# A change to a kernel

A Trainium2 kernel in raw Bass. Each change is traced through the code before it is run; then its result is given, and at the end why.

## The inputs

From the reference program:

~~~python
D_MODEL = 1024
BATCH = 1
SEQ = 256
DEPTH = 2
CHUNK = 64
Q_BLOCK = 128
RMS_EPS = 1e-6
FOX_HEADS = 4
FOX_HEAD_DIM = 64
DSA_HEADS = 4
DSA_HEAD_DIM = 64
DSA_KV_RANK = 128
IDX_HEADS = 8
IDX_HEAD_DIM = 32
IDX_TOPK = 256
RWKV_HEADS = 8
RWKV_HEAD_DIM = 64
RWKV_W_LORA = 64
RWKV_A_LORA = 64
RWKV_V_LORA = 32
RWKV_G_LORA = 128
RWKV_LN_EPS = 64e-5
FOX_W = FOX_HEADS * FOX_HEAD_DIM
DSA_W = DSA_HEADS * DSA_HEAD_DIM
RWKV_W = RWKV_HEADS * RWKV_HEAD_DIM
N_BRANCH = 3
GATE_W = N_BRANCH * D_MODEL
D_FF_DENSE = 2816
N_EXPERTS = 8
TOP_K_EXPERTS = 2
D_FF_EXPERT = 3584
FOX_COLS = (FOX_W, FOX_W, FOX_W, FOX_HEADS)
DSA_COLS = (DSA_W, DSA_KV_RANK, IDX_HEADS * IDX_HEAD_DIM, IDX_HEAD_DIM, IDX_HEADS)
RWKV_COLS = (RWKV_W, RWKV_W, RWKV_W, RWKV_W_LORA, RWKV_A_LORA, RWKV_G_LORA)
FOX_IN = sum(FOX_COLS)
DSA_IN = sum(DSA_COLS)
RWKV_IN = sum(RWKV_COLS)
D_IN = FOX_IN + DSA_IN + RWKV_IN + GATE_W
kernel_name = "hybrid_fox_dsa_rwkv7_moe_trunk"
~~~

The reference program's inputs, by name, type and shape:

~~~text
x: float32 [1, 256, 1024]
w_in: float32 [2, 1024, 6316]
b_gate: float32 [2, 3072]
g_mix: float32 [2, 1024]
fox_f_bias: float32 [2, 4]
dsa_kv_norm: float32 [2, 128]
dsa_w_uk: float32 [2, 4, 64, 128]
dsa_w_uv: float32 [2, 4, 128, 64]
rwkv_mu: float32 [2, 1792]
rwkv_w0: float32 [2, 512]
rwkv_w_up: float32 [2, 64, 512]
rwkv_a0: float32 [2, 512]
rwkv_a_up: float32 [2, 64, 512]
rwkv_g_up: float32 [2, 128, 512]
rwkv_k_k: float32 [2, 512]
rwkv_k_a: float32 [2, 512]
rwkv_r_k: float32 [2, 8, 64]
rwkv_ln_g: float32 [2, 512]
rwkv_ln_b: float32 [2, 512]
vres_down: float32 [1, 1024, 32]
vres_mu: float32 [1, 32]
vres_up: float32 [1, 32, 512]
vres_v0: float32 [1, 512]
p_fox: float32 [2, 256, 1024]
p_dsa: float32 [2, 256, 1024]
p_rwkv: float32 [2, 512, 1024]
w_out: float32 [2, 1024, 1024]
g_ffn: float32 [2, 1024]
ffn_w_gate: float32 [1, 1024, 2816]
ffn_w_up: float32 [1, 1024, 2816]
ffn_w_down: float32 [1, 2816, 1024]
router_w: float32 [1, 1024, 8]
router_b: float32 [1, 8]
moe_w_gate: float32 [1, 8, 1024, 3584]
moe_w_up: float32 [1, 8, 1024, 3584]
moe_w_down: float32 [1, 8, 3584, 1024]
g_final: float32 [1024]
~~~

## The kernel

This version passes the check below. Parts that the changes do not touch are left out, as marked.

~~~python
from contextlib import ExitStack
import concourse.bass as bass
from concourse import mybir
F32 = mybir.dt.float32
I32 = mybir.dt.int32
ALU = mybir.AluOpType
ACT = mybir.ActivationFunctionType
AX = mybir.AxisListType.X
PE_ENGINE = mybir.EngineType.PE
P = 128
D = 1024
KD = D // P
T = 256
NT = T // P
# ... lines 15 to 31 left out
NE = 8
FFE = 3584
NIT = 10
NPOS = 2 * NIT
LN_EPS = 64e-5
DECAY = 0.6065306597126334
NEG = -1e30
SLOT = KD * 512
CAP = 96
SCAP = 64
NG = CAP // 32
GROUPS = (NG, SCAP // 32)
NSLOT = sum(GROUPS)
NMAIN = NE // 2
# ... lines 46 to 52 stand in the diff
    with ctx:
        base = (nc.sbuf_base + 63) // 64 * 64
        end = nc.sbuf_usable_end
        cursor = [base]
        def place(name, shape, at=None, dt=F32):
# ... lines 58 to 60 left out
            if at is None:
                at = cursor[0]
                cursor[0] = (at + n + 31) // 32 * 32
            assert at + n <= end, (name, at + n, end)
            return nc.alloc_sbuf_tensor_at(name, shape, dt, offset=at)
        def overlay(at, limit, items):
            made = {}
            for name, shape in items:
# ... lines 69 to 75 left out
        ident = place("ident", [P, P])
# ... lines 77 to 88 left out
        iota = place("iota", [P, P])
        tab = place("tab", [1, NPOS + 2], dt=I32)
# ... lines 91 to 122 left out
        sq = place("sq", [P, KD, T])
        ring0 = cursor[0]
        NS, NSE = 3, 8
        slots = [place(f"slot{i}", [P, SLOT], ring0 + i * SLOT * 4) for i in range(NSE)]
# ... lines 127 to 152 left out
        aa, kk, kp, bb = (R2[n] for n in ("aa", "kk", "kp", "bb"))
# ... lines 154 to 186 left out
        xt = place("xt", [P, NT, D], r1)
# ... lines 188 to 190 left out
        E = overlay(moe0, end, [("ht", [P, NT, D]), ("xg", [P, NG, KD, 32]), ("Ys", [P, NG, 256]),
# ... lines 192 to 200 left out
        (ht, xg, Ys, SpT, Sl, Sp, lg, mr, sl, eqr, csr, nr, gt, ex, pos) = (E[n] for n in (
            "ht", "xg", "Ys", "SpT", "Sl", "Sp", "lg", "mr", "sl", "eqr", "csr", "nr", "gt", "ex", "pos"))
# ... lines 203 to 205 left out
        (tot, ekey, rank, small, place2, over, extra, cb, first, capx, count) = (E[n] for n in (
            "tot", "ekey", "rank", "small", "place2", "over", "extra", "cb", "first", "capx", "count"))
        eid, base, posI, gateI = (E[n] for n in ("eid", "base", "posI", "gateI"))
        F = overlay(lora0, lora1, [("gs", [P, NG, 512]), ("av", [P, NG, 512])])
        gs, av = F["gs"], F["av"]
        aT = place("aT", [P, NG, 16, 32], sq0)
        banks = [ctx.enter_context(nc.psum_tensor(f"bank{i}", [P, 512], F32)) for i in range(8)]
        def sem(name):
            return ctx.enter_context(nc.semaphore(name))
        S = {n: sem(n) for n in (
            "consts", "rows_in", "gmix_in", "gmix", "tok_std", "tok_inv", "diag", "x_in", "smallw_in", "vecs", "sq_ready", "std_ready", "h_ready",
            "x_ready", "squares", "added", "fox_z", "fox_e", "fox_l", "fox_F", "max_ready", "exp_ready", "p_ready",
            "css", "cstd", "cn_ready", "sel_ready", "shift_ready", "k_ready", "tanh_ready", "masks", "amasks", "w_zero",
            "cum_ready", "ksq", "kinv", "kk_ready", "rk_ready", "exps_ready", "ar_ready", "ginv",
            "v_ready", "lo_ready", "t_first", "ti_ready", "t_copied", "x_copied", "gn_ready", "gsq", "gstd", "o_ready", "merged",
# ... lines 221 to 226 left out
        slot_full = [sem(f"slot_full{i}") for i in range(NSE)]
        bank_full = [sem(f"bank_full{i}") for i in range(8)]
        bank_done = [sem(f"bank_done{i}") for i in range(8)]
        def need(eng, name, value):
            assert value > 0
            eng.wait_ge(S[name], value)
        def stepper(eng, name):
            n = [0]
            def step(ins):
                ins.then_inc(S[name], 1)
                n[0] += 1
# ... lines 238 to 266 left out
        loads = [0] * NSE
        load_at = {}
        def open_slot(pe, name):
# ... lines 270 to 273 left out
            pe.wait_ge(slot_full[s], 16 * loads[s])
# ... lines 275 to 279 left out
        def ring_at(n):
            return (n + NS) % NSE
        w_in = a["w_in"]
        def c3(t, k, n):
            return t[:, 0:k * n].rearrange("p (k n) -> p k n", k=k)
        def v2(bank):
            return bank[:, :].rearrange("p (m t) -> p m t", m=2)
# ... lines 287 to 294 left out
        def _(pe):
# ... lines 296 to 322 left out
            def token_sums(b, src, ks, first, last):
                for k in ks:
                    for tt in range(NT):
                        ins = mm(b[:, tt:tt + 1], src[:, k, tt * P:(tt + 1) * P], ones[:, 0:1],
                                 start=first and k == ks[0] and tt == 0, stop=last and k == ks[-1],
                                 skip_group_check=True)
# ... lines 329 to 364 left out
            for l in range(DEPTH):
# ... lines 366 to 475 left out
                half = {}
# ... lines 477 to 658 left out
                def filler():
                    nm, src, off, g, j = fill.pop(0)
                    n = f"{l}{nm}{g}"
                    if nm == "pd" and g == 0 and j == 0:
                        pe.wait_ge(slot_full[load_at[L + "pa"][0]], 16 * load_at[L + "pa"][1])
# ... lines 664 to 691 left out
                for c in range(NC):
# ... lines 693 to 712 left out
                    if c < NC - 1:
# ... lines 714 to 720 left out
                        for j in range(4):
                            for u in range(2):
                                ins = mm(bz[hs(u), j * HD:(j + 1) * HD], bt[hs(q), tt, head(u, j)],
                                         SA[hs(q), tt, col(u, j)], start=False, stop=j == 3,
                                         skip_group_check=True)
# ... lines 726 to 842 left out
                if l == 0:
# ... lines 844 to 849 left out
                    def dense(i, nf, first, last):
                        sl3 = [(sturn[0] + s) % NS for s in range(3)]
                        for s, name in enumerate(("gate", "up")):
                            si = sl3[s]
                            pe.wait_ge(slot_full[si], 16 * (loads[si] + 1) + i * 16)
# ... lines 855 to 866 left out
                        si = sl3[2]
                        pe.wait_ge(slot_full[si], 16 * (loads[si] + 1) + i * 16)
                        w = c3(slots[si], nf, D)
                        for g in range(nf // 2):
                            pe.wait_ge(bank_done[2 + g], fills[2 + g] + i + 1)
                            for m in range(KD):
                                for k in range(2 * g, 2 * g + 2):
                                    ins = mm(v2(banks[4 + m // 2])[:, m % 2, :], w[:, k, m * P:(m + 1) * P],
                                             hid[:, k, :], start=first and k == 0, stop=last and k == nf - 1,
                                             skip_group_check=True)
# ... lines 877 to 879 left out
                    for bi in range(4, 8):
                        mm(banks[bi][:, 0:1], cst[:, 0:1].broadcast_to([P, P]), cst[:, 0:1],
                           start=True, stop=False, skip_group_check=True).then_inc(bank_full[bi], 1)
# ... lines 883 to 902 left out
            loop_fill["e"] = (list(fills), list(loads))
            for bi in range(8):
                pe.wait_ge(bank_done[bi], fills[bi])
            def strip(t, p):
                return t.rearrange("r (b q c) -> r q b c", q=4, c=32)[:, p]
            def gather(ng):
                for g in range(ng):
                    for tt in range(NT):
                        for p in range(4):
                            ins = mm(banks[g][32 * p:32 * p + 32, 0:256].rearrange("s (b c) -> s b c", c=32),
                                     Sl[:, tt, 32 * g:32 * g + 32], strip(ht[:, tt, :], p),
                                     start=tt == 0, stop=tt == NT - 1)
                    ins.then_inc(S["xg_full"], 1)
            def scatter(ng):
                for j in range(2):
                    for g in range(ng):
                        for p in range(4):
                            ins = mm(v2(banks[SCAT[p]])[:, j, :], Ys[32 * p:32 * p + 32, g, j * P:(j + 1) * P],
# ... lines 921 to 1004 stand in the diff
                            ins = nc.tensor.transpose(o[:, tt * P:(tt + 1) * P],
# ... lines 1006 to 1038 stand in the diff
        def _(sp):
            def vec(tile, row, ap):
                n = ap.shape[0]
                sp.dma_start(rows[row:row + n, tile, :], ap).then_inc(S["rows_in"], 16)
            def lk(ap):
                return ap.rearrange("l (k p) -> (l k) p", p=P)
            sp.dma_start(xt[:, :, :], a["x"][0].rearrange("(t p) d -> p t d", p=P)).then_inc(S["x_in"], 16)
            sp.dma_start(rows[0:16, 0, :], lk(a["g_mix"])).then_inc(S["gmix_in"], 16)
            def load(name, width, views):
# ... lines 1048 to 1051 left out
                for i, (dst, src) in enumerate(views(slots[s])):
                    assert i == 0
                    sp.dma_start(dst, src).then_inc(slot_full[s], 16)
# ... lines 1055 to 1077 left out
            for l in range(DEPTH):
                L = f"{l}"
                load(L + "w0", 512, columns(l, FOX0, 512))
                if l == 0:
# ... lines 1082 to 1094 left out
                    sp.dma_start(b_rt[:, :], a["router_b"].broadcast_to([P, NE])).then_inc(S["rows_in"], 16)
# ... lines 1096 to 1101 left out
                sp.dma_start(w[:, :, 0:260], wv[:, :, FOX0 + 512:FOX0 + 772]).then_inc(slot_full[s], 16)
# ... lines 1103 to 1121 left out
                sp.dma_start(w[:, 2:4, :], a["p_dsa"][l].rearrange("(k p) n -> p k n", p=P)).then_inc(slot_full[s], 16)
                def paced(name, part, k, src, after):
# ... lines 1124 to 1128 left out
                    for i in range(4):
# ... lines 1130 to 1134 left out
                        else:
                            ins.then_inc(slot_full[s], 16)
# ... lines 1137 to 1143 left out
                if l == 0:
# ... lines 1145 to 1149 left out
                    for si, t_, src in ((0, c3(slots[sl3[0]], KD, 512), wg[:, :, 0:512]),
# ... lines 1151 to 1154 left out
                        sp.dma_start(t_, src).then_inc(slot_full[sl3[si]], 16)
                    with sp.Fori(1, DI) as i:
# ... lines 1157 to 1159 left out
                        sp.dma_start(c3(slots[sl3[0]], KD, 512), srcs[0]).then_inc(slot_full[sl3[0]], 16)
                        sp.wait_ge(bank_full[3], fl[3] + i)
                        sp.dma_start(c3(slots[sl3[1]], KD, 512), srcs[1]).then_inc(slot_full[sl3[1]], 16)
                        sp.wait_ge(S["down_done"], i)
                        sp.dma_start(c3(slots[sl3[2]], 4, D), srcs[2]).then_inc(slot_full[sl3[2]], 16)
                    c0 = DI * 512
                    sp.wait_ge(bank_full[1], fl[1] + DI)
                    sp.dma_start(c3(slots[sl3[0]], KD, 256), wg[:, :, c0:FF]).then_inc(slot_full[sl3[0]], 16)
                    sp.wait_ge(bank_full[3], fl[3] + DI)
                    sp.dma_start(c3(slots[sl3[1]], KD, 256), wu[:, :, c0:FF]).then_inc(slot_full[sl3[1]], 16)
                    sp.wait_ge(S["down_done"], DI)
                    sp.dma_start(c3(slots[sl3[2]], 2, D), wd[:, c0 // P:FF // P, :]).then_inc(slot_full[sl3[2]], 16)
# ... lines 1172 to 1177 left out
            def expert(e, free):
                n = 0
                for t_, half in ((mg, 0), (mu, 0), (mg, 1), (md, 0), (mu, 1), (md, 1)):
                    c0, width = HALVES[half]
                    nb_ = width // P
                    for q in range(4):
# ... lines 1184 to 1191 left out
                        sp.dma_start(dst, src.rearrange("o p k n -> (o p) k n")).then_inc(slot_full[ring_at(n)], 16)
                        n += 1
            need(sp, "merged", 8)
            def first_free(n):
# ... lines 1196 to 1198 left out
                if n >= NSE:
                    sp.wait_ge(S["slots_used"], n - NSE + 1)
            expert(0, first_free)
            sp.wait_ge(S["tab_ready"], 2)
            rest = sp.value_load(tab[0:1, NPOS + 1:NPOS + 2], min_val=1, max_val=NPOS - 1)
            with sp.Fori(0, rest) as i:
                e = sp.value_load(tab[0:1, bass.ds(i + 1, 1)], min_val=0, max_val=NE - 1)
                def free(n):
                    sp.wait_ge(S["slots_used"], i * NLOAD + (NLOAD + n - NSE + 1))
                expert(e, free)
            sp.dma_start(grow[:, :], a["g_final"].rearrange("(o d) -> o d", o=1).broadcast_to([P, D])).then_inc(S["g_row"], 16)
            for tt in range(NT):
                sp.wait_ge(S["out_tok"], 4 * tt + 4)
                sp.dma_start(out[0, tt * P:(tt + 1) * P, :], xt[:, tt, :]).then_inc(S["stored"], 16)
            sp.wait_ge(S["stored"], 16 * NT)
        @block.gpsimd
        def _(gp):
            count, sync = stepper(gp, "pool_step")
            def step(ins):
                count(ins)
                sync()
# ... lines 1220 to 1290 left out
            for l in range(DEPTH):
# ... lines 1292 to 1300 left out
                for lev in range(1, NLEV - 1):
                    for tt in range(NT):
# ... lines 1303 to 1308 left out
                        nc.gpsimd.tensor_tensor(Lo[:, tt, :, :], Bm[:, tt, :, :, 0, :].rearrange("p u j t -> p (u j) t"),
                                                level[:, lev:lev + 1, :].broadcast_to([P, 8, HC]),
                                                ALU.mult).then_inc(S["lo_ready"], 1)
                    if lev == 1:
                        need(gp, "lo_ready", l * (NLEV - 2) * NT + NT)
                        for q in range(2):
                            nc.gpsimd.memset(Tf[64 * q + 32:64 * q + 64, :, :, 0:32], 0.0).then_inc(S["t_copied"], 1)
                        need(gp, "t_copied", 6 * l + 2)
                need_sb(gp, f"{l}z{NLEV - 2}")
                need(gp, "lo_ready", (l + 1) * (NLEV - 2) * NT)
# ... lines 1319 to 1322 left out
                o = nsqs[l]
                for g in range(1, 3):
                    need(gp, "squares", 4 * (2 * l + 1) + g + 1)
                    if g > 1:
                        need(gp, "added", 2 * l + 1)
# ... lines 1328 to 1336 stand in the diff
            step, sync = stepper(act, "scalar_step")
            need(act, "consts", 1)
            def copy(o, i, scale=1.0):
                return A(o, i, ACT.Copy, scale=scale)
            def evac(name, o, sel=lambda b: b[:, :], scale=1.0):
                b = take(act, name)
                done(copy(o, sel(b), scale), name)
            def norm_sq(n, dst, x_part):
                for g in range(4):
                    x_part(g)
                    A(dst[:, 2 * g:2 * g + 2, :], x[:, 2 * g:2 * g + 2, :], ACT.Square,
                      scale=1 / 32).then_inc(S["squares"], 1)
# ... lines 1349 to 1362 left out
            def exps(n, l):
                for part, buf in enumerate((L0, L1b)):
                    need(act, "max_ready", 2 * n + part + 1)
                    for hh in range(4):
                        A(buf[:, hh, :], buf[:, hh, :], ACT.Exp, bias=st[:, 2 * (n % 2) + part, 1, hh:hh + 1],
                          scale=0.125, accum_out=st[:, 2 * (n % 2) + part, 2, hh:hh + 1]
                          ).then_inc(S["exp_ready"], 1)
            for l in range(DEPTH):
# ... lines 1371 to 1389 left out
                A(ccs[:, :], b[:, 0:T], ACT.Square, scale=KV ** -0.5).then_inc(S["css"], 1)
# ... lines 1391 to 1397 left out
                A(ft[:, :], ft[:, :], ACT.Exp, scale=-1.0).then_inc(S["fox_e"], 1)
# ... lines 1399 to 1475 left out
                A(em[:, :, :].rearrange("p j (c t) -> p j c t", c=NC), cumc[:, :, :, 1:], ACT.Exp,
                  scale=DECAY).then_inc(S["exps_ready"], 1)
# ... lines 1478 to 1508 left out
                for g in range(2):
                    need_sb(act, f"{l}gm{g}")
                    A(ysq[:, 2 * g:2 * g + 2, :], ym[:, 2 * g:2 * g + 2, :], ACT.Square, scale=0.125).then_inc(S["gsq"], 1)
# ... lines 1512 to 1520 left out
                if l == 0:
                    norm_std(2 * l + 1)
                    fl, _, _ = loop_fill["d"]
                    def silu(i, nf):
                        for g in range(nf // 2):
                            act.wait_ge(bank_full[g], i + (fl[g] + 1))
                            act.wait_ge(bank_done[2 + g], i + fl[2 + g])
                            A(hsig[:, 2 * g:2 * g + 2, :], v2(banks[g]), ACT.Silu).then_inc(bank_done[g], 1)
                    with act.Fori(0, DI) as i:
                        silu(i, 4)
                    silu(DI, 2)
            b = take(act, "rt")
            A(rst[:, :], b[:, 2 * NE:2 * NE + NT], ACT.Sqrt, bias=cst[:, 1:2]).then_inc(S["std_tok"], 1)
            need(act, "route", 1)
            need(act, "rs_tok", 1)
            for tt in range(NT):
                ins = A(ex[:, tt, :], lg[:, tt, :], ACT.Exp, bias=nr[:, tt:tt + 1])
                ins.then_inc(S["route_e"], 1)
# ... lines 1539 to 1578 stand in the diff
        @block.vector
        def _(dve):
            V = nc.vector
            tt_ = V.tensor_tensor
            step, sync = stepper(dve, "vector_step")
# ... lines 1584 to 1641 left out
            for l in range(DEPTH):
# ... lines 1643 to 1726 left out
                def shift(t0, t1, last=None, out=None):
# ... lines 1728 to 1730 left out
                    for t in range(t0, t1):
# ... lines 1732 to 1734 left out
                        if last and t == t1 - 1:
                            ins.then_inc(S[last], 1)
# ... lines 1737 to 1930 left out
                for g in range(4):
# ... lines 1932 to 1936 left out
                    tt_(sq[:, 2 * g:2 * g + 2, :], o, gates[:, 2 * g:2 * g + 2, :], ALU.add).then_inc(S["merged"], 1)
# ... lines 1938 to 1950 left out
                V.memset(cst[:, 6:7], 0.0).then_inc(S["x_ready"], 1)
                if l == 0:
# ... lines 1953 to 1963 left out
                    for g in range(4):
# ... lines 1965 to 1969 left out
                        tt_(o, o, v2(banks[4 + g]), ALU.add).then_inc(bank_done[4 + g], 1)
                    for g in range(4):
                        dve.wait_ge(bank_done[4 + g], fl[4 + g] + 1)
                    V.memset(cst[:, 6:7], 0.0).then_inc(S["x_ready"], 1)
# ... lines 1974 to 2025 left out
            def pick(where, ng):
                for t in range(NT):
                    ins = V.tensor_scalar(Sl[:, t, 0:32 * ng], iota[:, 0:32 * ng], where(t), None, ALU.is_equal)
                return ins
            V.memset(cst[:, 6:7], 0.0).then_inc(S["av_done"], 3)
            pick(lambda t: pos[:, t, 0:1], NG).then_inc(S["sel_item"], 1)
# ... lines 2032 to 2037 left out
            step(V.scalar_tensor_tensor(out=place2[:, :], in0=small[:, :], scalar=1.0 - 2 * NMAIN, in1=place2[:, :],
                                        op0=ALU.mult, op1=ALU.add))
            step(V.scalar_tensor_tensor(out=over[:, :], in0=small[:, :], scalar=float(CAP - SCAP), in1=over[:, :],
                                        op0=ALU.mult, op1=ALU.add))
            step(V.tensor_scalar(capx[:, :], small[:, :], float(SCAP - CAP), float(CAP), ALU.mult, ALU.add))
# ... lines 2043 to 2047 left out
            sync()
            step(V.tensor_tensor_scan(cb[:, :], extra[:, :], extra[:, :], 0.0, ALU.add, ALU.max))
            sync()
            def turn_slots(g):
                V.transpose(xg[:, g, :, :].rearrange("p k c -> p (k c)"), banks[g][:, 0:256]).then_inc(S["xg_done"], 1)
# ... lines 2053 to 2059 stand in the diff
                return t.unsqueeze(1).broadcast_to([P, NPOS, NE])
            def by_expert(t):
                return t.unsqueeze(2).broadcast_to([P, NPOS, NE])
            step(tt_(oh[:, :, :], by_expert(iota[:, 0:NPOS]), by_place(place2[:, :]), ALU.is_equal))
            step(tt_(ohx[:, :, :], by_expert(kj[:, :]), by_place(cb[:, :]), ALU.is_lt))
            sync()
            V.tensor_copy(tab[0:1, NPOS:NPOS + 2], count[:, :]).then_inc(S["tab_ready"], 1)
            step(tt_(ohf[:, :, :], by_expert(kj[:, :]), by_place(first[:, :]), ALU.is_lt))
            step(V.scalar_tensor_tensor(out=capx[:, :], in0=first[:, :], scalar=-float(CAP), in1=capx[:, :],
# ... lines 2069 to 2075 left out
            step(tt_(ohf[:, :, :], oh[:, :, :], by_place(iota[:, 0:NE]), ALU.mult))
# ... lines 2077 to 2081 left out
            V.tensor_copy(tab[0:1, 0:NPOS], eid[0:1, :]).then_inc(S["tab_ready"], 1)
            for src, dst in ((pos, posI), (gt, gateI)):
                step(tt_(pr[:, :, :, :], oh[:, :, :].unsqueeze(1).broadcast_to([P, NT, NPOS, NE]),
                         src[:, :, :].unsqueeze(2).broadcast_to([P, NT, NPOS, NE]), ALU.mult))
                sync()
                step(V.tensor_reduce(out=dst[:, :, :], in_=pr[:, :, :, :], op=ALU.add, axis=AX))
# ... lines 2088 to 2131 stand in the diff
                V.tensor_reduce(out=frs[:, t:t + 1], in_=fsq[:, t, :], op=ALU.add, axis=AX).then_inc(S["fin_sum"], 1)
                need(dve, "fin_ready", t + 1)
# ... lines 2134 to 2140 stand in the diff
        "rwkv_w0", "rwkv_w_up", "rwkv_a0", "rwkv_a_up", "rwkv_g_up", "rwkv_k_k", "rwkv_k_a", "rwkv_r_k",
        "rwkv_ln_g", "rwkv_ln_b", "vres_down", "vres_mu", "vres_up", "vres_v0", "p_fox", "p_dsa",
        "p_rwkv", "w_out", "g_ffn", "ffn_w_gate", "ffn_w_up", "ffn_w_down", "router_w", "router_b",
        "moe_w_gate", "moe_w_up", "moe_w_down", "g_final"]
def kernel(**inputs):
# ... lines 2146 to 2155 left out
    o = nc.dram_tensor("out_0", (1, T, D), F32, kind="ExternalOutput").ap()
# ... lines 2157 to 2159 left out
~~~

## The check

Each version is built for the chip and then run in the instruction-level simulator with its race detector on. The run must end, and the outputs must be finite and agree with the reference within bounds. A version can fail by a data race, a semaphore race, a deadlock, NaN or inf, wrong values, a read of memory that it has not written, or a refusal by the build. The simulator fills memory that was never written with NaN and refuses most reads of bytes that still belong to an earlier tile.

## Change 1, to the kernel above

~~~diff
--- before.py
+++ after.py
@@ -46,7 +46,7 @@
 HALVES = ((0, 512), (2048, 384))
 NLOAD = 24
 SCAT = (3, 4, 5, 7)
-FIN = (5, 3, 4, 6, 7, 0, 1, 2)
+FIN = (2, 5, 0, 1)
 NSMALL = 17
 def trunk(nc, a, out):
     ctx = ExitStack()
@@ -921,84 +921,62 @@
                                      SpT[32 * p:32 * p + 32, g, :], start=g == 0, stop=g == ng - 1)
                             if j == 1 and g == ng - 1:
                                 ins.then_inc(S["s_full"], 1)
-            pe.wait_ge(S["sel_item"], 1)
-            gather(NG)
-            item_reg = nc.alloc_registers("item", engines=[PE_ENGINE])
-            nc.regs_mov(item_reg, 0)
-            pe.br("item_loop")
-            with nc.body("item_loop", valid_engines=[PE_ENGINE]):
-                i = nc.snap(item_reg, min_val=0, max_val=NIT - 1)
-                for s, ng in enumerate(GROUPS):
-                    ahead = GROUPS[1 - s]
-                    done_half = (2 * NG * s, 2 * NG * s + ng)
-                    def slot(n):
-                        n += NLOAD * s
-                        si, r = ring_at(n), n // NSE
-                        pe.wait_ge(slot_full[si], i * 96 + 16 * (loads[si] + r + 1))
-                        return slots[si]
-                    def scatter_add():
-                        if s:
-                            pe.wait_ge(S["spt_done"], i * 3 + 3)
-                            pe.wait_ge(S["ys_act"], i * 2 + 2)
-                            pe.wait_ge(S["ys_dve"], i + 1)
-                        else:
-                            pe.wait_ge(S["spt_done"], i * 3 + 1)
-                            pe.wait_ge(S["ys_act"], i * 2 + 1)
-                        scatter(ahead)
-                    def project(full, n0, width, b0, free, between=None):
-                        for q in range(4):
-                            if q == 2 and between is not None:
-                                between()
-                            w = c3(slot(n0 + q), 2, 4 * width)
-                            for g in range(ng):
-                                if q == 0 and free is not None:
-                                    free(g)
-                                for kk in range(2):
-                                    k = 2 * q + kk
-                                    for p in range(4):
-                                        o = banks[b0 + g][32 * p:32 * p + 32, 0:width]
-                                        ins = mm(o.rearrange("s (b c) -> s b c", c=32), xg[:, g, k, :],
-                                                 strip(w[:, kk, :], p), start=k == 0, stop=k == KD - 1)
-                                if q == 3 and g < ng - 1:
-                                    ins.then_inc(S[full], 1)
-                            ins.then_inc(S["slots_used"], 1)
-                    def down(half, n0, q):
-                        nb_ = HALVES[half][1] // P
-                        w = c3(slot(n0 + q), nb_, D)
+            def item(s, i, j, last=False, hint=False):
+                ng, ahead, marked = GROUPS[s], GROUPS[1 - s], None
+                half_at = (2 * NG * s, 2 * NG * s + ng)
+                def slot(n):
+                    n += NLOAD * s
+                    si, r = ring_at(n), n // NSE
+                    pe.wait_ge(slot_full[si], i * 96 + 16 * (loads[si] + r + 1))
+                    return slots[si]
+                def added(n):
+                    pe.wait_ge(S["x_done"], i * 8 + n if s else j * 8 + (4 + n))
+                def scatter_add():
+                    if s:
+                        pe.wait_ge(S["spt_done"], i * 3 + 2)
+                        pe.wait_ge(S["ys_act"], i * 2 + 1)
+                        pe.wait_ge(S["ys_dve"], i + 1)
+                    else:
+                        pe.wait_ge(S["spt_done"], j * 3 + 3)
+                        pe.wait_ge(S["ys_act"], j * 2 + 2)
+                    scatter(ahead)
+                def project(full, n0, width, b0, free, between=None):
+                    for q in range(4):
+                        if q == 2 and between is not None:
+                            between()
+                        w = c3(slot(n0 + q), 2, 4 * width)
                         for g in range(ng):
-                            if q == 0:
-                                pe.wait_ge(S["aT_done"], i * 10 + (done_half[half] + g + 1))
-                                if half == 0 and g == 2:
-                                    pe.wait_ge(S["x_done"], i * 8 + 4)
-                            o = banks[7][:, 0:256] if g == 2 else banks[6][:, 256 * g:256 * g + 256]
-                            for b in range(nb_):
+                            if q == 0 and free is not None:
+                                free(g)
+                            for kk in range(2):
+                                k = 2 * q + kk
                                 for p in range(4):
-                                    ins = mm(o[32 * p:32 * p + 32, :], aT[:, g, nb_ * q + b, :],
-                                             w[:, b, 256 * p:256 * p + 256],
-                                             start=half == 0 and q == 0 and b == 0 and g != 1,
-                                             stop=half == 1 and q == 3 and b == nb_ - 1, skip_group_check=True)
-                            if half == 1 and q == 3 and g == 1 and ng > 2:
-                                ins.then_inc(S["d_full"], 1)
+                                    o = banks[b0 + g][32 * p:32 * p + 32, 0:width]
+                                    ins = mm(o.rearrange("s (b c) -> s b c", c=32), xg[:, g, k, :],
+                                             strip(w[:, kk, :], p), start=k == 0, stop=k == KD - 1)
+                            if q == 3 and g < ng - 1:
+                                ins.then_inc(S[full], 1)
                         ins.then_inc(S["slots_used"], 1)
-                    def gate_bank(g):
-                        pe.wait_ge(S["xg_done"], i * 5 + (NG * s + g + 1))
-                    def up_bank(g):
-                        pe.wait_ge(S["x_done"], i * 8 + (4 * s + g + 1))
-                    def gate_bank_again(g):
-                        pe.wait_ge(S["gs_done"], i * 10 + (done_half[0] + g + 1))
-                    project("gate_full", 0, 512, 0, gate_bank, scatter_add)
-                    project("up_full", 4, 512, 3, up_bank)
-                    project("gate_full", 8, 384, 0, gate_bank_again)
-                    if s:
-                        pe.wait_ge(S["tab_ready"], 2)
-                        items = pe.value_load(tab[0:1, NPOS:NPOS + 1], min_val=1, max_val=NIT - 1)
-                    for q in range(4):
-                        down(0, 12, q)
-                    project("up_full", 16, 384, 3, None)
-                    for q in range(4):
-                        down(1, 20, q)
-                        if s and q == 2:
-                            near_end = pe.mark_branch_hint_location()
+                def down(half, n0, q):
+                    nb_ = HALVES[half][1] // P
+                    w = c3(slot(n0 + q), nb_, D)
+                    for g in range(ng):
+                        if q == 0:
+                            pe.wait_ge(S["aT_done"], i * 10 + (half_at[half] + g + 1))
+                            if half == 0 and g == 2 and j is not None:
+                                added(4)
+                        apart = last or g == 2
+                        o = banks[7][:, 0:256] if apart and g else banks[6][:, 256 * g:256 * g + 256]
+                        for b in range(nb_):
+                            for p in range(4):
+                                ins = mm(o[32 * p:32 * p + 32, :], aT[:, g, nb_ * q + b, :],
+                                         w[:, b, 256 * p:256 * p + 256],
+                                         start=half == 0 and q == 0 and b == 0 and (apart or g == 0),
+                                         stop=half == 1 and q == 3 and b == nb_ - 1, skip_group_check=True)
+                        if half == 1 and q == 3 and g == 1 and ng > 2:
+                            ins.then_inc(S["d_full"], 1)
+                    ins.then_inc(S["slots_used"], 1)
+                def selection_t():
                     for g in range(ng):
                         o = banks[4][:, 0:256] if g == 2 else banks[3][:, 256 * g:256 * g + 256]
                         for tt in range(NT):
@@ -1006,33 +984,67 @@
                                                       Sp[:, tt, g, :, :].rearrange("p r c -> p (r c)"), ident[:, :])
                         if g:
                             ins.then_inc(S["spt_full"], 1)
+                def token_rows(p):
+                    for tt in range(NT):
+                        for k in range(2 * p, 2 * p + 2):
+                            mm(banks[FIN[p]][:, tt * 256 + (k % 2) * P:tt * 256 + (k % 2) * P + P],
+                               x[:, k, tt * P:(tt + 1) * P], ident[:, :], start=tt == 0 and k % 2 == 0, stop=False,
+                               skip_group_check=True)
+                def gate_bank(g):
+                    pe.wait_ge(S["xg_done"], i * 5 + (NG * s + g + 1))
+                def up_bank(g):
+                    added(g + 1)
+                def gate_bank_again(g):
+                    pe.wait_ge(S["gs_done"], i * 10 + (half_at[0] + g + 1))
+                project("gate_full", 0, 512, 0, gate_bank, None if j is None else scatter_add)
+                project("up_full", 4, 512, 3, None if j is None else up_bank)
+                project("gate_full", 8, 384, 0, gate_bank_again)
+                if last:
+                    added(4)
+                for q in range(4):
+                    down(0, 12, q)
+                    if last and q < 2:
+                        token_rows(q)
+                project("up_full", 16, 384, 3, None)
+                for q in range(4):
+                    down(1, 20, q)
+                    if last and q == 0:
+                        selection_t()
+                    if last and 0 < q < 3:
+                        token_rows(q + 1)
+                    if hint and q == 2:
+                        marked = pe.mark_branch_hint_location()
+                if not last:
+                    selection_t()
                     pe.wait_ge(S["sel_item"], i * 2 + (s + 2))
                     gather(ahead)
+                return marked
+            pe.wait_ge(S["sel_item"], 1)
+            gather(NG)
+            item(0, 0, None)
+            pe.wait_ge(S["tab_ready"], 2)
+            rounds = pe.value_load(tab[0:1, NPOS:NPOS + 1], min_val=1, max_val=NIT - 1)
+            item_reg = nc.alloc_registers("item", engines=[PE_ENGINE])
+            nc.regs_mov(item_reg, 0)
+            pe.br("item_loop")
+            with nc.body("item_loop", valid_engines=[PE_ENGINE]):
+                j = nc.snap(item_reg, min_val=0, max_val=NIT - 1)
+                item(1, j, j)
+                near_end = item(0, j + 1, j, hint=True)
                 nc.regs_alu(item_reg, item_reg, 1, op=ALU.add)
-                pe.br_lt(item_reg, items, on_true="item_loop", on_false="item_end").branch_hint(near_end)
+                pe.br_lt(item_reg, rounds, on_true="item_loop", on_false="item_end").branch_hint(near_end)
             nc.switch_bb("item_end")
-            pe.wait_ge(S["x_done"], items * 8)
-            pe.wait_ge(S["spt_done"], items * 3 + 1)
-            def token_rows(n):
-                tt, p = n // 4, n % 4
-                for k in range(2 * p, 2 * p + 2):
-                    mm(banks[FIN[n]][:, (k % 2) * P:(k % 2) * P + P], x[:, k, tt * P:(tt + 1) * P], ident[:, :],
-                       start=k % 2 == 0, stop=False, skip_group_check=True)
-            for n in range(3):
-                token_rows(n)
-            pe.wait_ge(S["ys_act"], items * 2 + 1)
-            token_rows(3)
-            pe.wait_ge(S["ys_dve"], items)
-            token_rows(4)
-            pe.wait_ge(S["xg_done"], items * 5 + 3)
-            for n in range(5, 8):
-                token_rows(n)
+            item(1, rounds, rounds, last=True)
+            pe.wait_ge(S["spt_done"], rounds * 3 + 3)
+            pe.wait_ge(S["ys_act"], rounds * 2 + 2)
+            pe.wait_ge(S["ys_dve"], rounds + 2)
             last = GROUPS[-1]
             for tt in range(NT):
                 for g in range(last):
                     for p in range(4):
-                        ins = mm(banks[FIN[4 * tt + p]][:, 0:256], SpT[32 * p:32 * p + 32, g, tt * P:(tt + 1) * P],
-                                 Ys[32 * p:32 * p + 32, g, :], start=False, stop=g == last - 1, skip_group_check=True)
+                        ins = mm(banks[FIN[p]][:, 256 * tt:256 * tt + 256],
+                                 SpT[32 * p:32 * p + 32, g, tt * P:(tt + 1) * P], Ys[32 * p:32 * p + 32, g, :],
+                                 start=False, stop=g == last - 1, skip_group_check=True)
                         if g == last - 1:
                             ins.then_inc(S["fin_full"], 1)
         @block.sync
@@ -1328,9 +1340,6 @@
                     nc.gpsimd.tensor_tensor(o[:, 0:2, :], o[:, 0:2, :], o[:, 2 * g:2 * g + 2, :],
                                             ALU.add).then_inc(S["added"], 1)
                 need(gp, "added", 2 * l + 2)
-            need(gp, "x_ready", 3)
-            nc.gpsimd.memset(Ys[:, :, :], 0.0).then_inc(S["ys_act"], 1)
-            nc.gpsimd.memset(SpT[:, :, :], 0.0).then_inc(S["spt_done"], 1)
         @block.scalar
         def _(act):
             A = nc.scalar.activation
@@ -1539,40 +1548,48 @@
             for tt in range(NT):
                 for g in range(2):
                     evac(f"ht{tt}{g}", ht[:, tt, 512 * g:512 * g + 512], scale=rst[:, tt:tt + 1])
+            def item(s, i, last=False):
+                ng = GROUPS[s]
+                def silu(half):
+                    width = HALVES[half][1]
+                    for g in range(ng):
+                        if g < ng - 1:
+                            act.wait_ge(S["gate_full"], i * 6 + (4 * s + (ng - 1) * half + g + 1))
+                        else:
+                            act.wait_ge(S["slots_used"], i * (2 * NLOAD) + (NLOAD * s + (4, 12)[half]))
+                        if half:
+                            act.wait_ge(S["av_done"], i * 10 + (NG + 2 * NG * s + g + 1))
+                        elif s:
+                            act.wait_ge(S["av_done"], i * 10 + (2 * NG + g + 1))
+                        else:
+                            act.wait_ge(S["av_done"], i * 10 + min(g + 2, NG))
+                        A(gs[:, g, 0:width], banks[g][:, 0:width], ACT.Silu).then_inc(S["gs_done"], 1)
+                silu(0)
+                silu(1)
+                act.wait_ge(S["spt_full"], i * 3 + (2 * s + 1))
+                A(SpT[:, 0:2, :], v2(banks[3]), ACT.Copy).then_inc(S["spt_done"], 1)
+                if s:
+                    act.wait_ge(S["slots_used"], i * (2 * NLOAD) + 2 * NLOAD)
+                else:
+                    act.wait_ge(S["spt_full"], i * 3 + 2)
+                    A(SpT[:, 2, :], banks[4][:, 0:256], ACT.Copy).then_inc(S["spt_done"], 1)
+                    act.wait_ge(S["d_full"], i + 1)
+                if last:
+                    A(Ys[:, 0, :], banks[6][:, 0:256], ACT.Copy).then_inc(S["ys_act"], 1)
+                else:
+                    A(Ys[:, 0:2, :], v2(banks[6]), ACT.Copy).then_inc(S["ys_act"], 1)
+            item(0, 0)
             act.wait_ge(S["tab_ready"], 2)
-            items = act.value_load(tab[0:1, NPOS:NPOS + 1], min_val=1, max_val=NIT - 1)
-            with act.Fori(0, items) as i:
-                for s, ng in enumerate(GROUPS):
-                    def silu(half):
-                        width = HALVES[half][1]
-                        for g in range(ng):
-                            if g < ng - 1:
-                                act.wait_ge(S["gate_full"], i * 6 + (4 * s + (ng - 1) * half + g + 1))
-                            else:
-                                act.wait_ge(S["slots_used"], i * (2 * NLOAD) + (NLOAD * s + (4, 12)[half]))
-                            if half:
-                                act.wait_ge(S["av_done"], i * 10 + (NG + 2 * NG * s + g + 1))
-                            elif s:
-                                act.wait_ge(S["av_done"], i * 10 + (2 * NG + g + 1))
-                            else:
-                                act.wait_ge(S["av_done"], i * 10 + min(g + 2, NG))
-                            A(gs[:, g, 0:width], banks[g][:, 0:width], ACT.Silu).then_inc(S["gs_done"], 1)
-                    silu(0)
-                    silu(1)
-                    act.wait_ge(S["spt_full"], i * 3 + (2 * s + 1))
-                    A(SpT[:, 0:2, :], v2(banks[3]), ACT.Copy).then_inc(S["spt_done"], 1)
-                    if s:
-                        act.wait_ge(S["slots_used"], i * (2 * NLOAD) + 2 * NLOAD)
-                    else:
-                        act.wait_ge(S["spt_full"], i * 3 + 2)
-                        A(SpT[:, 2, :], banks[4][:, 0:256], ACT.Copy).then_inc(S["spt_done"], 1)
-                        act.wait_ge(S["d_full"], i + 1)
-                    A(Ys[:, 0:2, :], v2(banks[6]), ACT.Copy).then_inc(S["ys_act"], 1)
+            rounds = act.value_load(tab[0:1, NPOS:NPOS + 1], min_val=1, max_val=NIT - 1)
+            with act.Fori(0, rounds) as j:
+                item(1, j)
+                item(0, j + 1)
+            item(1, rounds, last=True)
             A(junk[:, :], cst[:, 4:5], ACT.Sqrt)
             for tt in range(NT):
                 for p in range(4):
                     need(act, "fin_full", 4 * tt + p + 1)
-                    A(sq[:, 4 * tt + p, :], banks[FIN[4 * tt + p]][:, 0:256], ACT.Square, scale=1 / 32,
+                    A(sq[:, 4 * tt + p, :], banks[FIN[p]][:, 256 * tt:256 * tt + 256], ACT.Square, scale=1 / 32,
                       accum_out=fsq[:, tt, p:p + 1]).then_inc(S["fin_sq"], 1)
                 need(act, "fin_sum", tt + 1)
                 A(frs[:, tt:tt + 1], frs[:, tt:tt + 1], ACT.Sqrt, bias=cst[:, 1:2]).then_inc(S["fin_ready"], 1)
@@ -2053,7 +2070,7 @@
             for g in range(NG):
                 dve.wait_ge(S["xg_full"], g + 1)
                 turn_slots(g)
-            step(V.tensor_scalar(count[:, 0:1], cb[0:1, NE - 1:NE], float(NMAIN), None, ALU.add))
+            step(V.tensor_scalar(count[:, 0:1], cb[0:1, NE - 1:NE], NMAIN - 1.0, None, ALU.add))
             step(V.tensor_scalar(count[:, 1:2], cb[0:1, NE - 1:NE], 2.0, 2.0 * NMAIN - 1.0, ALU.mult, ALU.add))
             step(tt_(first[:, :], cb[:, :], extra[:, :], ALU.subtract))
             def by_place(t):
@@ -2088,44 +2105,58 @@
                 sync()
             step(tt_(posI[:, :, :], posI[:, :, :], base[:, :].unsqueeze(1).broadcast_to([P, NT, NPOS]), ALU.subtract))
             sync()
-            dve.wait_ge(S["tab_ready"], 2)
-            items = dve.value_load(tab[0:1, NPOS:NPOS + 1], min_val=1, max_val=NIT - 1)
-            with dve.Fori(0, items) as i:
-                for s, ng in enumerate(GROUPS):
-                    ahead = GROUPS[1 - s]
-                    half_at = (2 * NG * s, 2 * NG * s + ng)
-                    slots4 = iota[:, 0:32 * ng].rearrange("p (g c) -> p g c", c=32).unsqueeze(2).broadcast_to(
-                        [P, ng, 4, 32])
-                    def act_up(half):
-                        width = HALVES[half][1]
-                        for g in range(ng):
-                            if g < ng - 1:
-                                dve.wait_ge(S["up_full"], i * 6 + (4 * s + (ng - 1) * half + g + 1))
-                            else:
-                                dve.wait_ge(S["slots_used"], i * (2 * NLOAD) + (NLOAD * s + (8, 20)[half]))
-                            dve.wait_ge(S["gs_done"], i * 10 + (half_at[half] + g + 1))
-                            tt_(av[:, g, 0:width], gs[:, g, 0:width], banks[3 + g][:, 0:width],
-                                ALU.mult).then_inc(S["av_done"], 1)
-                            dve.wait_ge(S["av_done"], i * 10 + (NG + half_at[half] + g + 1))
-                            V.transpose(aT[:, g, 0:width // 32, :].rearrange("p b c -> p (b c)"),
-                                        av[:, g, 0:width]).then_inc(S["aT_done"], 1)
+            def item(s, i, j, last=False):
+                ng, ahead = GROUPS[s], GROUPS[1 - s]
+                half_at = (2 * NG * s, 2 * NG * s + ng)
+                slots4 = iota[:, 0:32 * ng].rearrange("p (g c) -> p g c", c=32).unsqueeze(2).broadcast_to([P, ng, 4, 32])
+                def at(t, tt, n):
+                    c = i * 2 + (s + n)
+                    return t[:, tt, c:c + 1] if j is None else t[:, tt, bass.ds(c, 1)]
+                def act_up(half):
+                    width = HALVES[half][1]
+                    for g in range(ng):
+                        if g < ng - 1:
+                            dve.wait_ge(S["up_full"], i * 6 + (4 * s + (ng - 1) * half + g + 1))
+                        else:
+                            dve.wait_ge(S["slots_used"], i * (2 * NLOAD) + (NLOAD * s + (8, 20)[half]))
+                        dve.wait_ge(S["gs_done"], i * 10 + (half_at[half] + g + 1))
+                        tt_(av[:, g, 0:width], gs[:, g, 0:width], banks[3 + g][:, 0:width],
+                            ALU.mult).then_inc(S["av_done"], 1)
+                        dve.wait_ge(S["av_done"], i * 10 + (NG + half_at[half] + g + 1))
+                        V.transpose(aT[:, g, 0:width // 32, :].rearrange("p b c -> p (b c)"),
+                                    av[:, g, 0:width]).then_inc(S["aT_done"], 1)
+                if j is not None:
                     for p in range(4):
-                        dve.wait_ge(S["s_full"], i * 8 + (4 * s + p + 1))
+                        dve.wait_ge(S["s_full"], i * 8 + (p + 1) if s else j * 8 + (p + 5))
                         o = x[:, 2 * p:2 * p + 2, :]
                         tt_(o, o, v2(banks[SCAT[p]]), ALU.add).then_inc(S["x_done"], 1)
-                    pick(lambda t: posI[:, t, bass.ds(i * 2 + (s + 1), 1)], ahead)
-                    for t in range(NT):
-                        ins = V.tensor_scalar(Sp[:, t, 0:ng, :, :], slots4, posI[:, t, bass.ds(i * 2 + s, 1)],
-                                              gateI[:, t, bass.ds(i * 2 + s, 1)], ALU.is_equal, ALU.mult)
-                    ins.then_inc(S["sel_item"], 1)
-                    act_up(0)
-                    act_up(1)
-                    if ng > 2:
-                        dve.wait_ge(S["slots_used"], i * (2 * NLOAD) + NLOAD)
-                        V.tensor_copy(Ys[:, 2, :], banks[7][:, 0:256]).then_inc(S["ys_dve"], 1)
+                if not last:
+                    if j is None:
+                        dve.wait_ge(S["xg_full"], NG)
+                    pick(lambda t: at(posI, t, 1), ahead)
+                for t in range(NT):
+                    ins = V.tensor_scalar(Sp[:, t, 0:ng, :, :], slots4, at(posI, t, 0), at(gateI, t, 0),
+                                          ALU.is_equal, ALU.mult)
+                ins.then_inc(S["sel_item"], 1)
+                act_up(0)
+                act_up(1)
+                if ng > 2:
+                    dve.wait_ge(S["slots_used"], i * (2 * NLOAD) + NLOAD)
+                    V.tensor_copy(Ys[:, 2, :], banks[7][:, 0:256]).then_inc(S["ys_dve"], 1)
+                if last:
+                    dve.wait_ge(S["slots_used"], i * (2 * NLOAD) + 2 * NLOAD)
+                    V.tensor_copy(Ys[:, 1, :], banks[7][:, 0:256]).then_inc(S["ys_dve"], 1)
+                else:
                     for g in range(ahead):
                         dve.wait_ge(S["xg_full"], i * 5 + (NG + 2 * s + g + 1))
                         turn_slots(g)
+            item(0, 0, None)
+            dve.wait_ge(S["tab_ready"], 2)
+            rounds = dve.value_load(tab[0:1, NPOS:NPOS + 1], min_val=1, max_val=NIT - 1)
+            with dve.Fori(0, rounds) as j:
+                item(1, j, j)
+                item(0, j + 1, j)
+            item(1, rounds, rounds, last=True)
             need(dve, "g_row", 16)
             for t in range(NT):
                 need(dve, "fin_sq", 4 * t + 4)
@@ -2134,7 +2165,7 @@
                 step(V.reciprocal(frs[:, t:t + 1], frs[:, t:t + 1]))
                 sync()
                 for p in range(4):
-                    V.scalar_tensor_tensor(out=xt[:, t, 256 * p:256 * p + 256], in0=banks[FIN[4 * t + p]][:, 0:256],
+                    V.scalar_tensor_tensor(out=xt[:, t, 256 * p:256 * p + 256], in0=banks[FIN[p]][:, 256 * t:256 * t + 256],
                                            scalar=frs[:, t:t + 1], in1=grow[:, 256 * p:256 * p + 256],
                                            op0=ALU.mult, op1=ALU.mult).then_inc(S["out_tok"], 1)
 _INS = ["x", "w_in", "b_gate", "g_mix", "fox_f_bias", "dsa_kv_norm", "dsa_w_uk", "dsa_w_uv", "rwkv_mu",
~~~

### Trace

1. The diff, hunk by hunk.
 - `FIN` goes from eight banks to four, `(2, 5, 0, 1)`.
 - PE: the pair loop becomes `item(0,0,None)`, a loop over j of `item(1,j,j)` and `item(0,j+1,j)`, then `item(1,rounds,rounds,last=True)`. In the last item banks 6 and 7 split the down result, and `token_rows` and `selection_t` move inside it. The final scatter puts both tt in one bank at `256 * tt`.
 - Pool: the memsets of `Ys` and `SpT` go, with one `ys_act` and one `spt_done`.
 - ACT: the same rotation; the last `Ys` copy covers group 0 only; the Squares read `banks[FIN[p]][:, 256*tt:...]`.
 - DVE: `count[:, 0]` drops by one; the same rotation; an extra `xg_full` wait; last `Ys[:, 1]` from bank 7; the output reads the half banks.

2. Trip counts. `count[:, 0:1]` is cb + 3, so `rounds` is items − 1. With cb = 0, rounds = 3: (0,0), then (1,0)(0,1), (1,1)(0,2), (1,2)(0,3), then (1,3). That is 8 expert slots. SP loads one and then `rest` = 2·0 + 7 = 7. They agree. Each slot takes 24 loads, 48 per pair, 6 per ring slot, hence `i * 96`.

3. Does dropping the Pool increments shift a count? `spt_done` now gains 2 in (0,i) and 1 in (1,i). The (1,0) scatter waits for 2, `ys_act` 1 and `ys_dve` 1, all made by (0,0). The (0,1) scatter waits `j * 3 + 3` = 3 and `ys_act` 2, made by (1,0). At the middle trip j = 1, (1,1) waits 5, 3, 2; the increments so far are 3+2, 2+1 and 2. At the end the waits are 12, 8 and `rounds + 2` = 5; `ys_dve` gets four from s=0 and one from the last copy. All reachable, and each counts the exact producer.

4. Are the memset bytes still needed? The first scatter is in (1,0) with `ahead` = 3. It reads `Ys[:,0:3]` and `SpT[:,0:3]`, all written in (0,0). The s=0 scatter reads two groups, just rewritten by s=1. Closed by the waits of step 3.

5. `s_full` and `x_done`. (1,0) gives 1 to 4; DVE waits `i * 8 + (p + 1)` = 1..4. (0,1) gives 5 to 8; DVE waits `j * 8 + (p + 5)` = 5..8. `added(n)` matches: (1,0) waits for n, (0,1) for 4+n. With j None there is no scatter, and banks 3 to 7 are free since every bank passed `pe.wait_ge(bank_done[bi], fills[bi])`.

6. Selection buffers in the first item. `pick` rewrites `Sl`, which the first gather reads. Formerly `s_full` ordered this; now `dve.wait_ge(S["xg_full"], NG)` does. `sel_item` is 1 from the first pick and 2 after (0,0), and PE waits `i * 2 + (s + 2)` = 2. Column indices: with rounds = 9, the last item reads c = 19 of NPOS 20; (0,9) picks with c = 19. In range.

7. Gate side. `xg_done` starts with 3; (0,0) turns two groups (4, 5); (1,0) waits `NG * s + g + 1` = 4, 5. (1,0) turns three (6..8) and (0,1) waits 6..8. ACT's `av_done` waits keep their form, ten per pair after the initial 3. Closed.

8. Accumulation flags in `down`. For ordinary items g=0 starts bank 6 and g=1 does not; g=2 starts bank 7, as before. The last item has g=0 in bank 6 and g=1 in bank 7, each with its own start per quadrant. Bank 7 was last read by the x add, and `if last: added(4)` covers that. ACT's `Ys[:,0]` and DVE's `Ys[:,1]` both wait for `slots_used` 2·NLOAD, on different banks.

9. `token_rows` in the last item. p=0 writes bank 2, whose last reader is the (0,rounds) silu; the scatter's `spt_done` wait comes after that ACT read. p=1 writes bank 5, covered by `added(4)`. p=2 and 3 write banks 0 and 1 after `down(1, 20, 1)` and `(…, 2)`; the q=0 `aT_done` waits follow DVE's `gs_done` waits, so both silus are over. `x` is complete up to the last item through `added(4)`. `start` is set once per bank (tt=0, even k), and the three other 128-column pieces meet clear bits and overwrite. Each later scatter with `start=False` meets set bits and adds. Values come out right.

10. `selection_t` in the last item writes bank 3 after down(1,20,0). The second up half was read before the transposes that give `aT_done`. ACT waits `spt_full` i·3+3 and no later PE instruction writes bank 3. Closed.

11. Final scatter against its readers. The PE loop runs tt, g, p; at g=1 each p gives `fin_full`. With tt=0, p=0 it gives 1 on bank 2 columns 0..255. ACT waits `4 * tt + p + 1` = 1 and then runs Square on `banks[FIN[p]][:, 256*tt:...]`, that is bank 2 columns 0..255, all four quadrants. Meanwhile PE has three matmuls left for tt=0 and then, with tt=1, g=0, p=0, writes bank 2 columns 256..511, all four quadrants. Is there a wait between these? The loop holds only `mm` and `then_inc`; the last PE waits, on `spt_done`, `ys_act` and `ys_dve`, stand before it. Nothing makes tt=1 wait for `fin_sq`. The same holds for banks 5, 0 and 1.

12. Do disjoint columns excuse it? By the Trainium skill's PSUM page, a TensorE write and a ScalarE read in one bank and quadrant at the same time collide whatever the columns, and protection must be by bank × quadrant. The old `FIN` gave each (tt, p) its own bank, so tt=1 writes never touched a bank under reading. The new one pairs them.

13. A second case: after `fin_ready` for tt=0, DVE reads bank FIN[p] columns 0..255 for the output while ACT runs the tt=1 Square on the same bank, columns 256..511. `fin_ready` orders neither against the other. The same page counts reads against reads by two engines as collisions too.

14. Deadlock: the last item takes no `sel_item` wait and no gather, and DVE skips its turns there, so nobody waits for an absent `xg_full`. `sq` overlays `aT`, but `fin_full` follows every `down` matmul in PE order.

15. Weighing. Counts, values and initialised bytes hold. The exposed place is the shared FIN bank: the tt=1 matmul write against ACT's tt=0 Square, first met on bank 2, with no order on any schedule. The ACT/DVE read pair comes after. The forecast is a bank conflict reported as a data race; what remains open is whether the detector judges by bank or by bytes, since the bytes are disjoint.

Verdict before the run: it fails with a data race (chance of passing: 35 in 100).

### Result

The version failed with a data race.

~~~text
PsumBankConflict: PSUM bank conflict (core 0): Activation READ(bank2) and the earlier PE WRITE(bank2) both use PSUM bank 2, partitions 0-31, and nothing orders them: the earlier instruction is PE instruction #8894 and engine Activation is only synchronized with PE instructions through #8886.
Prior Instruction I-7108 :  PE Matmult out=[dt.float32@bank2_set+256:[[512, 128], [1, 256]]] in=[dt.float32@Ys_179_set+256:[[768, 32], [1, 256]], dt.float32@SpT_180_set+384:[[768, 32], [1, 128]]] start_tensor_calc=False stop_tensor_calc=True tile_size=(32, 128) tile_position=(0, 0)  update:S[fin_full]++1
Current Instruction I-8549 : ACT Activation wait:S[fin_full]>=1 out=[dt.float32@sq_92_set:[[2048, 128], [1, 256]], dt.float32@fsq_71_set:[[8, 128], [1, 1]]] in=[dt.float32@bank2_set:[[512, 128], [1, 256]], 0, 0.03125, 0] func=ActivationFunctionType.Square  update:S[fin_sq]++1
~~~

## Trying a fix

Step 11 found it. PE #8894 is the tt=1, g=1, p=0 matmul (`bank2_set+256`, SpT +384); ACT's Square is tt=0, p=0, synchronized only through #8886, eight matmuls earlier. Keeping tokens apart by bank also cures step 13's reads; pairing p then needs a later `fin_full` wait.

~~~diff
--- before.py
+++ after.py
@@ -985,10 +985,10 @@
                         if g:
                             ins.then_inc(S["spt_full"], 1)
-                def token_rows(p):
-                    for tt in range(NT):
-                        for k in range(2 * p, 2 * p + 2):
-                            mm(banks[FIN[p]][:, tt * 256 + (k % 2) * P:tt * 256 + (k % 2) * P + P],
-                               x[:, k, tt * P:(tt + 1) * P], ident[:, :], start=tt == 0 and k % 2 == 0, stop=False,
-                               skip_group_check=True)
+                def token_rows(n):
+                    tt, k0 = n // 2, 4 * (n % 2)
+                    for k in range(k0, k0 + 4):
+                        mm(banks[FIN[n]][:, (k % 4) * P:(k % 4) * P + P],
+                           x[:, k, tt * P:(tt + 1) * P], ident[:, :], start=k == k0, stop=False,
+                           skip_group_check=True)
                 def gate_bank(g):
                     pe.wait_ge(S["xg_done"], i * 5 + (NG * s + g + 1))
@@ -1043,5 +1043,5 @@
                 for g in range(last):
                     for p in range(4):
-                        ins = mm(banks[FIN[p]][:, 256 * tt:256 * tt + 256],
+                        ins = mm(banks[FIN[2 * tt + p // 2]][:, 256 * (p % 2):256 * (p % 2) + 256],
                                  SpT[32 * p:32 * p + 32, g, tt * P:(tt + 1) * P], Ys[32 * p:32 * p + 32, g, :],
                                  start=False, stop=g == last - 1, skip_group_check=True)
@@ -1589,6 +1589,6 @@
             for tt in range(NT):
                 for p in range(4):
-                    need(act, "fin_full", 4 * tt + p + 1)
-                    A(sq[:, 4 * tt + p, :], banks[FIN[p]][:, 256 * tt:256 * tt + 256], ACT.Square, scale=1 / 32,
+                    need(act, "fin_full", 4 * tt + 2 * (p // 2) + 2)
+                    A(sq[:, 4 * tt + p, :], banks[FIN[2 * tt + p // 2]][:, 256 * (p % 2):256 * (p % 2) + 256], ACT.Square, scale=1 / 32,
                       accum_out=fsq[:, tt, p:p + 1]).then_inc(S["fin_sq"], 1)
                 need(act, "fin_sum", tt + 1)
@@ -2166,5 +2166,5 @@
                 sync()
                 for p in range(4):
-                    V.scalar_tensor_tensor(out=xt[:, t, 256 * p:256 * p + 256], in0=banks[FIN[p]][:, 256 * t:256 * t + 256],
+                    V.scalar_tensor_tensor(out=xt[:, t, 256 * p:256 * p + 256], in0=banks[FIN[2 * t + p // 2]][:, 256 * (p % 2):256 * (p % 2) + 256],
                                            scalar=frs[:, t:t + 1], in1=grow[:, 256 * p:256 * p + 256],
                                            op0=ALU.mult, op1=ALU.mult).then_inc(S["out_tok"], 1)
~~~

Token tile 0 now uses banks 2 and 5, tile 1 banks 0 and 1, so neither PE writes nor DVE output reads share a bank with the other tile's Squares. Within a tile, ACT waits for 2 or 4 (then 6 or 8), after both matmuls into its bank. Each `token_rows` call still opens the same bank at the same place, with eight 128-column pieces per tile. The risk left is a second fault in the rotated loops that the early stop hid. Chance of passing: 86 in 100.

The patched version failed with a data race.

~~~text
PsumBankConflict: PSUM bank conflict (core 0): PE WRITE(bank2) and the earlier PE WRITE(bank2) both use PSUM bank 2, partitions 0-31, and nothing orders them: the earlier instruction is PE instruction #8882 and engine PE is only synchronized with PE instructions through #8881. PSUM collision: two Tensor Engine matmuls from different row tiles (stationary operands at SBUF partitions 0 and 32, tiling mode 32x128) write the same PSUM bank quadrant (partitions 0-127 and 0-127) without ordering. The PE array runs different row tiles of one tiling mode concurrently; on trn2 this is NRT error 1004 (PSUM_COLLISION) at 4 or more fp32 columns per matmul and silently wrong sums at 1-2 columns. Order the two with a semaphore wait, or put them on different banks. (neuron-cc's scheduler fences such pairs, in a pass concourse does not run; Tile serializes the accesses to each PSUM bank.)
[cut]
~~~

### A second try, on top of the first

The first try's patch was wrong; its cause was right. The run stops earlier, so it says nothing yet of the old pair. PE #8882 is tt=0, g=0, p=0, counted back four from #8886, which was g=1, p=0. The next matmul, p=1, takes `SpT` and `Ys` from partition 32, another row tile, and the patch sent both to bank 2 by `FIN[2 * tt + p // 2]`. Queue order does not separate row tiles. The layout of change 1, `FIN[p]`, keeps each bank to one row tile, so it returns. The repair then orders reuse in time: before tt=1 writes bank `FIN[p]`, ACT's Square and DVE's output read of tt=0 there are to be over. DVE's `out_tok` increment for p follows all four Squares through `fin_sq` and `fin_ready`, so PE waiting for `p + 1` covers both readers.

~~~diff
--- before.py
+++ after.py
@@ -985,10 +985,10 @@
                         if g:
                             ins.then_inc(S["spt_full"], 1)
-                def token_rows(n):
-                    tt, k0 = n // 2, 4 * (n % 2)
-                    for k in range(k0, k0 + 4):
-                        mm(banks[FIN[n]][:, (k % 4) * P:(k % 4) * P + P],
-                           x[:, k, tt * P:(tt + 1) * P], ident[:, :], start=k == k0, stop=False,
-                           skip_group_check=True)
+                def token_rows(p):
+                    for tt in range(NT):
+                        for k in range(2 * p, 2 * p + 2):
+                            mm(banks[FIN[p]][:, tt * 256 + (k % 2) * P:tt * 256 + (k % 2) * P + P],
+                               x[:, k, tt * P:(tt + 1) * P], ident[:, :], start=tt == 0 and k % 2 == 0, stop=False,
+                               skip_group_check=True)
                 def gate_bank(g):
                     pe.wait_ge(S["xg_done"], i * 5 + (NG * s + g + 1))
@@ -1043,5 +1043,7 @@
                 for g in range(last):
                     for p in range(4):
-                        ins = mm(banks[FIN[2 * tt + p // 2]][:, 256 * (p % 2):256 * (p % 2) + 256],
+                        if tt and g == 0:
+                            need(pe, "out_tok", p + 1)
+                        ins = mm(banks[FIN[p]][:, 256 * tt:256 * tt + 256],
                                  SpT[32 * p:32 * p + 32, g, tt * P:(tt + 1) * P], Ys[32 * p:32 * p + 32, g, :],
                                  start=False, stop=g == last - 1, skip_group_check=True)
@@ -1589,6 +1591,6 @@
             for tt in range(NT):
                 for p in range(4):
-                    need(act, "fin_full", 4 * tt + 2 * (p // 2) + 2)
-                    A(sq[:, 4 * tt + p, :], banks[FIN[2 * tt + p // 2]][:, 256 * (p % 2):256 * (p % 2) + 256], ACT.Square, scale=1 / 32,
+                    need(act, "fin_full", 4 * tt + p + 1)
+                    A(sq[:, 4 * tt + p, :], banks[FIN[p]][:, 256 * tt:256 * tt + 256], ACT.Square, scale=1 / 32,
                       accum_out=fsq[:, tt, p:p + 1]).then_inc(S["fin_sq"], 1)
                 need(act, "fin_sum", tt + 1)
@@ -2166,5 +2168,5 @@
                 sync()
                 for p in range(4):
-                    V.scalar_tensor_tensor(out=xt[:, t, 256 * p:256 * p + 256], in0=banks[FIN[2 * t + p // 2]][:, 256 * (p % 2):256 * (p % 2) + 256],
+                    V.scalar_tensor_tensor(out=xt[:, t, 256 * p:256 * p + 256], in0=banks[FIN[p]][:, 256 * t:256 * t + 256],
                                            scalar=frs[:, t:t + 1], in1=grow[:, 256 * p:256 * p + 256],
                                            op0=ALU.mult, op1=ALU.mult).then_inc(S["out_tok"], 1)
~~~

Each bank again holds one row tile. PE's tt=1 write to a bank waits for `out_tok` 1 to 4, which follows every tt=0 Square and that bank's DVE read; ACT's tt=1 Squares follow through `fin_full`, closing step 13 too. No deadlock: DVE's tt=0 output needs only `fin_full` 4, given before the first new wait. SP's waits for 4 and 8 are untouched. The risk left is a later fault or a value error, since no run has reached the end. Chance of passing: 88 in 100.

The patched version passed the check.

The pass confirms that the `out_tok` waits order the reuse of the four banks and that nothing later failed; the patched version was not run on a chip. The patch cures the fault and keeps the four banks. No tt=1 scatter matmul can now start before all four tt=0 Squares are over; it may still run beside DVE's tt=0 output reads of the other banks. The forecast's "needs only `fin_full` 4" is false: DVE's output also needs `g_row` 16, which SP raises before its `out_tok` waits.

## Why change 1 failed

The deciding rule, in the message and on the Trainium skill's PSUM page, is that two engines are kept apart by bank and partition quadrant. Before the change `FIN` held eight distinct banks, one for each (tt, p), so no tt=1 write touched a bank under reading.

The first try met a second rule: two TensorE matmuls from different row tiles of one tiling mode may not write one bank and quadrant without ordering, and queue order is not enough. In the final scatter each p is its own row tile, so two values of p need either different banks or a wait or an explicit drain between them, while the two tt of one p are the same row tile.

A chip would be exposed too: the skill measures `PSUM_COLLISION` and wrong reads for overlapping TensorE writes and ScalarE reads. Not run there.

The trace in hindsight. Steps 11 and 12 decided it, and both hold. Step 11 named the g=0 write of tt=1; the message names the g=1 write to the same columns, four matmuls later, with the same cause.

The first result settles step 15's doubt: disjoint bytes in one bank are still reported. Step 13's ACT and DVE read pair was not reached by that run; in the patched version the tt=1 Square of a bank follows DVE's tt=0 read of it through `out_tok` and `fin_full`. Step 5 rested partly on left-out lines for the early use of the banks. Step 6 is wrong to credit the order of the first item's `pick` to `s_full` before and to the added `xg_full` wait now: in both versions DVE has already waited for `xg_full` 1 to 3 in the loop that calls `turn_slots(g)` before the items.

To carry over. When a change packs two results into one PSUM bank, check, wherever they share a quadrant, that the write of each half is ordered, before or after, against every other engine's read or write of the other half, that the two halves' readers on different engines are ordered, and that matmuls of the two halves from different row tiles of one tiling mode have a wait or an explicit drain between them; disjoint columns do not help.
